# A change to a kernel

A Trainium2 kernel in Tile for eight cores. Each change is traced through the code before it is run; then its result is given, and at the end why.

## The inputs

From the reference program:

~~~python
D_MODEL = 1024
BATCH = 1
SEQ = 1024
DEPTH = 1
SB_HEAD_DIM = 64
SB_WIDTH = D_MODEL // 4
SB_HEADS = SB_WIDTH // SB_HEAD_DIM
SB_BLOCK = 128
DN_HEAD_DIM = 128
DN_WIDTH = D_MODEL // 2
DN_HEADS = DN_WIDTH // DN_HEAD_DIM
DN_CONV = 4
DN_CHUNK = 64
HG_VAL_DIM = 64
HG_KEY_DIM = 64
HG_WIDTH = D_MODEL // 4
HG_HEADS = HG_WIDTH // HG_VAL_DIM
HG_KEY_WIDTH = HG_HEADS * HG_KEY_DIM
HG_CHUNK = 16
D_MIX = SB_WIDTH + DN_WIDTH + HG_WIDTH
SPLIT_SIZES = (SB_WIDTH, SB_WIDTH, SB_WIDTH,
               3 * DN_WIDTH, DN_WIDTH, DN_HEADS, DN_HEADS,
               HG_KEY_WIDTH, HG_KEY_WIDTH, HG_WIDTH, HG_WIDTH)
D_IN_PROJ = sum(SPLIT_SIZES)
D_FF = -(-8 * D_MODEL // (3 * 256)) * 256
EPS = 1e-6
kernel_name = "hybrid_sb_gdn_hgrn2_trunk"
_drawn_inputs = setup_float32
def setup_float32(seed: int = 0) -> dict:
    key = jax.random.key(0)
    ks = jax.random.split(key, 20)
    f32 = jnp.float32
    def gain(k, shape):
        return 1.0 + 0.02 * jax.random.normal(k, shape, f32)
    dt = jnp.exp(jax.random.uniform(ks[6], (DEPTH, DN_HEADS), f32, math.log(1e-3), math.log(1e-1)))
    return {
        "x": jax.random.normal(ks[0], (BATCH, SEQ, D_MODEL), f32),
        "norm1": gain(ks[1], (DEPTH, D_MODEL)),
        "w_in": jax.random.normal(ks[2], (DEPTH, D_MODEL, D_IN_PROJ), f32) * D_MODEL ** -0.5,
        "sb_gain": gain(ks[3], (DEPTH, SB_HEAD_DIM)),
        "dn_conv": jax.random.normal(ks[4], (DEPTH, DN_CONV, 3 * DN_WIDTH), f32) * DN_CONV ** -0.5,
        "dn_a_log": jnp.log(jax.random.uniform(ks[5], (DEPTH, DN_HEADS), f32, 1.0, 16.0)),
        "dn_dt_bias": dt + jnp.log(-jnp.expm1(-dt)),
        "dn_gain": gain(ks[7], (DEPTH, DN_HEAD_DIM)),
        "hg_lb_logits": 0.1 * jax.random.normal(ks[8], (DEPTH, HG_KEY_WIDTH), f32),
        "hg_gain": gain(ks[9], (DEPTH, HG_VAL_DIM)),
        "w_out": jax.random.normal(ks[10], (DEPTH, D_MIX, D_MODEL), f32) * D_MIX ** -0.5,
        "norm2": gain(ks[11], (DEPTH, D_MODEL)),
        "w_gate": jax.random.normal(ks[12], (DEPTH, D_MODEL, D_FF), f32) * D_MODEL ** -0.5,
        "w_up": jax.random.normal(ks[13], (DEPTH, D_MODEL, D_FF), f32) * D_MODEL ** -0.5,
        "w_down": jax.random.normal(ks[14], (DEPTH, D_FF, D_MODEL), f32) * D_FF ** -0.5,
        "final_norm": gain(ks[15], (D_MODEL,)),
    }
def setup_float32(seed=0):
    import zlib
    import numpy as np
    out = dict(_drawn_inputs(seed))
    spreads = {}
    factors = {'norm1': 3.024,
     'sb_gain': 5.097,
     'dn_gain': 7.365,
     'hg_gain': 8.0,
     'norm2': 4.456,
     'final_norm': 2.861}
    for name, (base, spread) in spreads.items():
        noise = np.random.default_rng([zlib.crc32(name.encode()), seed]).standard_normal(out[name].shape)
        drawn = base * np.exp(spread * noise) if base else spread * noise
        out[name] = __import__('jax').numpy.asarray(drawn.astype(out[name].dtype))
    for name, factor in factors.items():
        out[name] = (out[name] * factor).astype(out[name].dtype)
    return out
def setup_inputs():
    return {k: jnp.asarray(v).astype(jnp.bfloat16) for k, v in setup_float32(0).items()}
~~~

## The kernel

This version passes the check below. Parts that the changes do not touch are left out, as marked.

~~~python
import numpy as np
import ml_dtypes
import concourse.bass as bass
from concourse import mybir
from concourse.kernels.custom_comms.mesh import (
    tile_mesh_alltoall_device,
)
from concourse.libnrt import CoreAddress, get_dma_mask_from_physical, logical_to_physical_core_id
F32 = mybir.dt.float32
BF = mybir.dt.bfloat16
AF = mybir.ActivationFunctionType
OP = mybir.AluOpType
AX = mybir.AxisListType
EPS = 1e-6
LE = "natural_log_exp_and_others"
# ... lines 16 to 21 stand in the diff
    return {}
def _tables():
    i = np.arange(128)
    t = {}
    t["ident"] = np.eye(128)
    t["tri"] = (i[:, None] <= i[None, :]).astype(np.float64)
    t["negm"] = np.where(i[None, :] >= i[:, None], 0.0, -1e30)
    lm = []
    for s in LEVELS:
        m = np.zeros((128, 128))
# ... lines 32 to 35 left out
    t["lmask"] = np.concatenate(lm, 1)
    t["sbm"] = np.where(i[None, :] < i[:, None], 0.0, -1e30)
    a = np.arange(32)
    ps = i % 32
    hm = []
    for s in LOW:
        if s == 0:
            hm.append((ps[:, None] == a[None, :]).astype(np.float64))
        else:
            hm.append(((ps[:, None] // (2 * s) == a[None, :] // (2 * s)) & ((ps[:, None] // s) % 2 == 0)
                       & ((a[None, :] // s) % 2 == 1)).astype(np.float64))
    t["hmask"] = np.concatenate(hm, 1)
    t["bmask"] = (i[:, None] // 32 == i[None, :] // 32).astype(np.float64)
    return t
def kernel(tc, ins, outs):
    nc = tc.nc
    V, S, G, T, SP = nc.vector, nc.scalar, nc.gpsimd, nc.tensor, nc.sync
    act = S.activation
    tabs = _tables()
    x, w_in, out = ins["x"], ins["w_in"], outs[0]
    pid = nc.partition_id()
    spid = SP.partition_id()
    from contextlib import ExitStack
    st = ExitStack()
    with st:
        pers = st.enter_context(tc.sbuf_pool(name="pers", bufs=1))
        def P(shape, dt, name, pool=pers):
            return pool.tile(shape, dt, name=name)
        def banks(ps, two):
            def pp(dt=F32):
                return ps.tile([128, 512 if dt == F32 else 1024], dt, name="pp", tag="pp", bufs=4)
            def pq(dt=F32):
                n = 1024 if two else 512
# ... lines 69 to 86 stand in the diff
        V.memset(one1[:], 1.0)
        S.preload_act_table_set(LE)
        n12 = P([16, 128], BF, "n12")
        w_out_t = P([128, 8, 1024], BF, "w_out_t")
# ... lines 91 to 99 left out
        ab = ExitStack()
        phAB = ab.enter_context(tc.sbuf_pool(name="phAB", bufs=1))
        hT = P([128, 8, 1024], BF, "hT", phAB)
        w6 = P([128, 8, 384], BF, "w6", phAB)
        wab = P([128, 8, 2], BF, "wab", phAB)
        cvr = P([12, 128], BF, "cvr", phAB)
        scal = P([128, 2], BF, "scal", phAB)
        wz = P([128, 8, 768], BF, "wz", phAB)
        hTo = P([128, 8, 128], BF, "hTo", phAB)
        x_all = P([128, 8, 1024], BF, "x_all", phAB)
# ... lines 110 to 117 stand in the diff
        def ldw(j):
            off = SP.snap(A[j] + 64 * r4 + sel * (B[j] - A[j]) + 64 * selr)
            SP.dma_start(out=w6[:, :, 64 * j:64 * (j + 1)], in_=win_v[:, :, bass.ds(off, 64)])
# ... lines 121 to 144 stand in the diff
        SP.dma_start(out=gains[:, 64:128], in_=ins["hg_gain"][0:1, :].broadcast_to([128, 64]))
        SP.dma_start(out=gains[:, 128:256], in_=ins["dn_gain"][0:1, :].broadcast_to([128, 128]))
        SP.dma_start(out=x_own[:], in_=x[0, bass.ds(spid * 128, 128), :])
        wo = ins["w_out"][0]
        SP.dma_start(out=w_out_t[0:64, 0:4, :], in_=wo[0:256, :].rearrange("(h p) c -> p h c", p=64))
        SP.dma_start(out=w_out_t[64:128, 0:4, :], in_=wo[768:1024, :].rearrange("(h p) c -> p h c", p=64))
        SP.dma_start(out=w_out_t[:, 4:8, :], in_=wo[256:768, :].rearrange("(h p) c -> p h c", p=128))
        wgv = ins["w_gate"][0].rearrange("(k p) c -> p k c", p=128)
        wuv = ins["w_up"][0].rearrange("(k p) c -> p k c", p=128)
        for c in range(3):
            cs = slice(512 * c, 512 * c + 512)
            SP.dma_start(out=wg_t[:, :, cs], in_=wgv[:, :, cs])
            SP.dma_start(out=wu_t[:, :, cs], in_=wuv[:, :, cs])
# ... lines 158 to 161 left out
        ab.close()
        tile_mesh_alltoall_device(tc, recv[:], send[:], replica_groups=GROUP)
        with tc.psum_pool(name="psC", bufs=1) as psum, tc.manual_schedule(engines=ENG):
            _post(nc, tc, dict(locals()))
def norm_scale(E, ss, rstd, n_el):
# ... lines 167 to 175 stand in the diff
    T.transpose(pt[:, 0:16], E["n12"][:, :], ident[0:16, 0:16])
    V.tensor_copy(n12c[:], pt[:, 0:16])
# ... lines 178 to 184 stand in the diff
        G.tensor_tensor(sl, sl, bc(64), OP.mult)
    ssp = [pool.tile([128, 2], F32, name="ss", tag="ss", bufs=4) for _ in range(4)]
    ss = [ssp[n // 2][:, n % 2:n % 2 + 1] for n in range(8)]
# ... lines 188 to 248 stand in the diff
    G.tensor_tensor(E["hTo"][:], E["hT"][:, :, bass.ds(gpid * 128, 128)],
                    E["n1c"].unsqueeze(2).broadcast_to([128, 8, 128]), OP.mult)
def _gate_parts(nc, E, dn):
    V, T, G, S = nc.vector, nc.tensor, nc.gpsimd, nc.scalar
    act, pq, hTo, wz, gmul, gains = E["act"], E["pq"], E["hTo"], E["wz"], E["gmul"], E["gains"]
    ez = E["apool"].tile([128, 768], F32, name="ez", tag="ez")
    G.tensor_copy(gmul[:, 0:4, 0:64], gains[:, 0:64].unsqueeze(1).broadcast_to([128, 4, 64]))
    st = {}
    def mm(k):
        if k == 0:
            if dn:
                st["z"], st["g"] = pq()[:], pq()[:]
            else:
                t = pq()
# ... lines 263 to 265 left out
    def acts(i=None):
        if i in (None, 0):
            act(ez[:, 0:512], st["z"], AF.Exp, scale=-1.0)
            st["zs"] = E["apool"].tile([128, 512], F32, name="zs", tag="sgk" if dn else "f512", bufs=2 if dn else 3)
            act(st["zs"][:], st["z"], AF.Copy)
        if i in (None, 1):
            act(ez[:, 512:768], st["g"][:, 0:256], AF.Exp, scale=-1.0)
        if i in (None, 2):
            act(ez[:], ez[:], AF.Ln, bias=1.0)
        if i in (None, 3):
            act(ez[:], ez[:], AF.Exp, scale=-1.0)
    def fin():
        G.tensor_tensor(ez[:, 0:512], st["zs"][:], ez[:, 0:512], OP.mult)
        G.tensor_tensor(gmul[:, 0:4, 64:128], ez[:, 512:768].rearrange("p (h c) -> p h c", h=4),
# ... lines 280 to 284 left out
def _post(nc, tc, E):
    V, S, G, T, SP = nc.vector, nc.scalar, nc.gpsimd, nc.tensor, nc.sync
    act, ident, ins = E["act"], E["ident"], E["ins"]
    pp, pq = E["banks"](E["psum"], False)
    recv, gmul, w_out_t, x_own, n2c = E["recv"], E["gmul"], E["w_out_t"], E["x_own"], E["n2c"]
    wg_t, wu_t, P = E["wg_t"], E["wu_t"], E["P"]
# ... lines 291 to 296 left out
    for c in range(0, 1280, 512):
        cs, gs = slice(c, min(1280, c + 512)), slice(1536 + c, min(2816, 2048 + c))
        SP.dma_start(out=wg2[:, :, cs], in_=E["wgv"][:, :, gs])
        SP.dma_start(out=wu2[:, :, cs], in_=E["wuv"][:, :, gs])
# ... lines 301 to 303 left out
        SP.dma_start(out=wd_t[:, j:j2, :], in_=wdv[:, j:j2, :])
    SP.dma_start(out=fin_g[:], in_=ins["final_norm"].rearrange("(a c) -> a c", a=1).broadcast_to([128, 1024]))
# ... lines 306 to 326 left out
    def spin(n):
        for _ in range(n):
            T.matmul(warm[:], ident[:], w_out_t[:, 0, 0:512], start=True, stop=True)
    for kh in range(2):
        for hf in range(2):
            cs = slice(512 * hf, 512 * hf + 512)
# ... lines 333 to 336 left out
    for hf in range(2):
        cs = slice(512 * hf, 512 * hf + 512)
# ... lines 339 to 344 left out
    for hf in range(2):
        cs = slice(512 * hf, 512 * hf + 512)
        V.tensor_tensor(x1[:, cs], pso[hf][:], x_own[:, cs], OP.add)
    for hf in range(2):
        cs = slice(512 * hf, 512 * hf + 512)
# ... lines 350 to 386 left out
    for hf in range(2):
        cs = slice(512 * hf, 512 * hf + 512)
# ... lines 389 to 400 left out
    with tc.collective(replica_groups=GROUP, shared_outs=[every[:]], sems=7) as cc:
        for arm in tc.SwitchCoreId([ET.Pool, ET.SP, ET.Activation]):
# ... lines 403 to 408 left out
            else:
                SP.dma_start(out=ov[:, 0, :], in_=fin[:])
                cc.wait_entry_barrier(synchronizes=[every[:]])
                for r in range(1, 8):
                    n = bin(get_dma_mask_from_physical(phys[r], phys[0])).count("1")
                    cc.wait_inc(cc.sems[r - 1], n, acquire=[every[:, r, :]])
                    (SP if r % 2 == 0 else S).dma_start(out=ov[:, r, :], in_=every[:, r, :])
def _sb_hg(nc, tc, E):
    V, S, G, T = nc.vector, nc.scalar, nc.gpsimd, nc.tensor
    act = S.activation
    hT, w6, ident, identf = E["hT"], E["w6"], E["ident"], E["identf"]
    sbm, hmask, bmask, eps = E["sbm"], E["hmask"], E["bmask"], E["eps"]
    send, wz = E["send"], E["wz"]
    with (tc.sbuf_pool(name="shp", bufs=1) as pool, tc.psum_pool(name="ps_shp", bufs=1) as psum,
          tc.manual_schedule(engines=ENG)):
        pp, pq = E["pp"], E["pq"] = E["banks"](psum, True)
        def P(shape, dt, name):
            return pool.tile(shape, dt, name=name)
        f512 = lambda nm: pool.tile([128, 512], F32, name=nm, tag="f512", bufs=3)
# ... lines 428 to 434 left out
        early = {}
        def kk_mm(half, k):
            if k == 0:
                early["kk"] = pp()
# ... lines 439 to 448 stand in the diff
        def zsig(i):
            hh = i // 4
            L = 128 * (i + 1)
            r = slice(64 * hh, 64 * hh + 64)
            z = pq()
            qs = sbq[r, 128 * (i % 4):128 * (i % 4) + 128]
            for c0 in range(0, L, 512):
                c1 = min(L, c0 + 512)
                T.matmul(z[:, c0:c1], qs, kk[r, c0:c1], start=True, stop=False, skip_group_check=True)
            T.matmul(z[:, L - 128:L], ident[:], sbm, start=False, stop=True, skip_group_check=True)
            kps[i] = P([128, L], F32, "kp%d" % i)
            act(kps[i][:], z[:, 0:L], AF.Sigmoid, scale=-0.125)
        wts = {}
        def scan(i):
            L = 128 * (i + 1)
            Pt = pool.tile([128, 1026], F32, name="Pt", tag="Pt", bufs=2)
            G.memset(Pt[:, L:L + 1], 1.0)
            V.tensor_tensor_scan(Pt[:, 0:L][:, ::-1], kps[i][:][:, ::-1], zer[:].broadcast_to([128, L]), 1.0,
                                 OP.mult, OP.add)
            wts[i] = pool.tile([128, 1024], BF, name="wt", tag="hh", bufs=2)
            G.tensor_tensor(wts[i][:, 0:L], Pt[:, 1:L + 1], Pt[:, 0:L], OP.subtract)
        def tr(i, eng=None):
            L = 128 * (i + 1)
            pw = pp(BF)
            for j in range(i + 1):
                T.transpose(pw[:, 128 * j:128 * j + 128], wts[i][:, 128 * j:128 * j + 128], ident[:])
            wT = pool.tile([128, 1024], BF, name="wT", tag="wT", bufs=2)
            if eng is V:
                V.tensor_copy(wT[:, 0:L], pw[:, 0:L])
            else:
                act(wT[:, 0:L], pw[:, 0:L], AF.Copy)
            wts[i] = wT
# ... lines 481 to 484 left out
        def proj(slot):
            ps = pp()
            for k in range(8):
                for hh in range(2):
                    T.matmul(ps[64 * hh:64 * hh + 64, :], w6[:, k, 64 * slot:64 * slot + 64],
# ... lines 490 to 496 stand in the diff
        zsig(3)
        kk_ev(1)
        scan(3)
        zsig(7)
        scan(7)
        hf_ps = proj(2)
        kk_ = P([128, 512], BF, "kk_")
        act(kk_[:], hf_ps[:], AF.Sigmoid, scale=-1.0)
        zsig(6)
        hq_ps = proj(3)
# ... lines 507 to 511 left out
        S.preload_act_table_set(LE)
# ... lines 513 to 516 left out
        act(t1[:], t1[:], AF.Exp, scale=-1.0)
        act(t1[:], t1[:], AF.Ln, bias=1.0)
# ... lines 519 to 522 left out
        V.scalar_tensor_tensor(logf[:], hf_ps[:], 0.0, t1[:], OP.min, OP.subtract)
        b = P([128, 512], F32, "b")
        for c in range(4):
            cs = slice(128 * c, 128 * c + 128)
            V.tensor_tensor_scan(b[:, cs], logf[:, cs], zer[:].broadcast_to([128, 128]), 0.0, OP.add, OP.add)
# ... lines 528 to 536 left out
        bc = b[:].rearrange("p (c t) -> p c t", t=128)
# ... lines 538 to 567 left out
        gmm, gacts, gfin, gfin2 = _gate_parts(nc, E, False)
# ... lines 569 to 599 left out
        qdec = P([128, 512], BF, "qdec")
        G.tensor_tensor(qdec[:], qq[:], e[:], OP.mult)
        kvp = pp()
        for hh in range(2):
# ... lines 604 to 615 left out
        for hh in range(2):
# ... lines 617 to 661 left out
        for hh in range(2):
# ... lines 663 to 690 left out
        spin = lambda n: [T.matmul(warm[:], ident[:], wz[:, 0, 0:512], start=True, stop=True) for _ in range(n)]
        ops_ = pp()
        for n in range(8):
            c, hh = n % 4, n // 4
            T.matmul(ops_[:, 64 * n:64 * n + 64], ST[:, n, :], VI[:, n, 64:128], start=True, stop=False)
            T.matmul(ops_[:, 64 * n:64 * n + 64], qdec[:, 128 * c:128 * c + 128], Sbf[:, n, :], start=False, stop=True)
        spin(6)
# ... lines 698 to 703 left out
        def red(u):
            V.tensor_reduce(ssx[:, 8 * u:8 * u + 8], sqs[u][:].rearrange("p (n c) -> p n c", n=8), axis=AX.X, op=OP.add)
            norm_scale(E, ssx[:, 8 * u:8 * u + 8], ssx[:, 8 * u:8 * u + 8], 64)
        def put(u):
            V.tensor_tensor(send[:, :, 64 * u:64 * u + 64], srcs[u].rearrange("p (n c) -> p n c", n=8),
                            ssx[:, 8 * u:8 * u + 8].unsqueeze(2).broadcast_to([128, 8, 64]), OP.mult)
# ... lines 710 to 714 left out
def _dn(nc, tc, E):
    V, S, G, T = nc.vector, nc.scalar, nc.gpsimd, nc.tensor
    act = S.activation
    hT, w6, wab, cvr, scal = E["hT"], E["w6"], E["wab"], E["cvr"], E["scal"]
    ident, tri, negm, lmask, eps, one1 = (E[k] for k in ("ident", "tri", "negm", "lmask", "eps", "one1"))
    send, wz = E["send"], E["wz"]
    with (tc.sbuf_pool(name="dnp", bufs=1) as pool, tc.psum_pool(name="ps_dnp", bufs=1) as psum,
          tc.manual_schedule(engines=ENG)):
        pp, pq = E["pp"], E["pq"] = E["banks"](psum, False)
        def P(shape, dt, name, tag=None):
            return pool.tile(shape, dt, name=name, tag=tag or name)
        E["apool"] = pool
# ... lines 727 to 733 stand in the diff
                T.matmul(ps[:], w6[:, k, 128 * slot[j]:128 * slot[j] + 128], hT[:, k, 512 * half:512 * half + 512],
                         start=k == 0, stop=k == 7)
                if k % step == step - 1 and k < 7:
                    yield
            dst = pre[j][:, 3 + 512 * half:3 + 512 * half + 512]
            if eng is V:
# ... lines 740 to 762 stand in the diff
        xa = P([128, 8], F32, "xa")
# ... lines 764 to 890 stand in the diff
        brk = P([128, 8], F32, "brk")
        V.tensor_tensor(brk[:], beta[:], rk[:], OP.mult)
# ... lines 893 to 899 stand in the diff
            pv4 = lambda t, h: t[g][:].rearrange("p (b h s) -> p b h s", h=2, s=s)[:, :, h, :]
            q1 = pp()
            for c in range(4):
                n = 4 * g + c
                T.matmul(q1[:, 64 * c:64 * c + 64].rearrange("p (b s) -> p b s", s=s), N[:, n, :], v1(X, n, 0),
                         start=True, stop=True)
            msk = lmask[:, 64 * li:64 * li + 64]
            if s == 64:
                V.tensor_tensor(v4(Q, 0), q1[:, 0:256].rearrange("p (n s) -> p n s", n=4),
                                msk.unsqueeze(1).broadcast_to([128, 4, 64]), OP.mult)
            else:
                V.tensor_tensor(Q[:, 4 * g:4 * g + 4, :].rearrange("p n (b h s) -> p n b h s", h=2, s=s)[:, :, :, 0, :],
                                q1[:, 0:256].rearrange("p (n b s) -> p n b s", n=4, s=s),
                                msk.rearrange("p (b s) -> p b s", s=s).unsqueeze(1).broadcast_to([128, 4, 64 // s, s]),
                                OP.mult)
            yield
            if li < 6:
                for n in range(4 * g, 4 * g + 4):
                    T.matmul(pv(XP, n, 0), Y[:, n, :], v1(Q, n, 0), start=False, stop=False, skip_group_check=True)
                act(v4(X, 0), pv4(XP, 0), AF.Copy)
            for n in range(4 * g, 4 * g + 4):
                T.matmul(pv(YP, n, 1), Q[:, n, :], v1(Y, n, 1), start=False, stop=False, skip_group_check=True)
            if g == 1:
                act(v4(Y, 1), pv4(YP, 1), AF.Copy)
            else:
                V.tensor_copy(v4(Y, 1), pv4(YP, 1))
        Vt = P([128, 8, 128], BF, "Vt")
        def convv(g):
            ps = pp()
# ... lines 929 to 935 stand in the diff
            act(Vt[:, 4 * g:4 * g + 4, :], ps[:].rearrange("p (n c) -> p n c", n=4), AF.Silu)
            yield
        VK = P([128, 8, 256], BF, "VK")
        KA = P([128, 8, 256], BF, "KA")
        b8 = lambda a: a.unsqueeze(2).broadcast_to([128, 8, 128])
        ktm = P([128, 8, 128], BF, "ktm")
        def ktok():
            ptk = pp(BF)
            for n in range(8):
                T.transpose(ptk[:, 128 * n:128 * n + 128], sil[:, 1, 128 * n:128 * n + 128], ident[:])
            return ptk
        def ktok2(ptk):
# ... lines 948 to 957 stand in the diff
                n = 4 * g + c
                T.matmul(ps2[:, 128 * c:128 * c + 128], sil[:, 1, 128 * n:128 * n + 128], sil[:, 0, 128 * n:128 * n + 128],
                         start=True, stop=True)
            return ps2
        def attd(g, ps2, c):
            n = 4 * g + c
# ... lines 964 to 1011 stand in the diff
        gmm, gacts, gfin, gfin2 = _gate_parts(nc, E, True)
        for li in range(7):
            lg = [level(li, g) for g in range(2)]
            next(lg[0])
            next(lg[1])
# ... lines 1017 to 1024 stand in the diff
        RT = P([128, 8, 128], BF, "RT", "pre1")
        def uw(n):
            ps = pp()
            T.matmul(ps[:, 0:256], Y[:, n, :], VK[:, n, :], start=True, stop=True)
            act(UW[:, n, :], ps[:, 0:256], AF.Copy, scale=brk[:, n:n + 1])
        def prt(n):
            ps = pp()
            T.matmul(ps[:, 0:256], UW[:, n, 128:256], KA[:, n, :], start=True, stop=True)
            V.tensor_copy(PT[:, n, :], ps[:, 0:128])
            V.tensor_tensor(RT[:, n, :], ps[:, 128:256], qdec[:, n, :], OP.add)
        for n in range(10):
            if n < 8:
# ... lines 1037 to 1044 stand in the diff
        OPS = [pq(), pq()]
        warm = pp()
        spin = lambda n: [T.matmul(warm[:], ident[:], wz[:, 0, 0:512], start=True, stop=True) for _ in range(n)]
        sso = P([128, 8], F32, "sso")
        jk = P([128, 128], BF, "jk")
        ssq = P([128, 8], F32, "ssq")
        V.tensor_scalar(ssq[:], sst[:, 0:8], 128.0 * EPS, None, OP.mult)
        def onorm(lo, hi):
            V.scalar_tensor_tensor(sso[:, lo:hi], sso[:, lo:hi], 1.0 / 128, ssq[:, lo:hi], OP.mult, OP.add)
            act(sso[:, lo:hi], sso[:, lo:hi], AF.Ln)
            act(sso[:, lo:hi], sso[:, lo:hi], AF.Exp, scale=-0.5)
        for n in range(8):
            o = OPS[n % 2][:, 128 * (n // 2):128 * (n // 2) + 128]
            if n < 7:
                ps = pp()
                T.matmul(ps[:, 0:128], KA[:, n, 0:128], UW[:, n, 0:128], start=True, stop=n == 0)
                if n > 0:
                    T.matmul(ps[:, 0:128], PT[:, n, :], Sb[:, n, :], start=False, stop=True)
                    V.scalar_tensor_tensor(Sb[:, n + 1, :], Sf[(n + 1) % 2][:], cd[:, n:n + 1], ps[:, 0:128], OP.mult, OP.add)
                    if n < 6:
                        V.scalar_tensor_tensor(Sf[n % 2][:], Sf[(n + 1) % 2][:], cd[:, n:n + 1], ps[:, 0:128], OP.mult, OP.add)
                else:
                    V.tensor_copy(Sb[:, 1, :], ps[:, 0:128])
                    V.tensor_copy(Sf[0][:], ps[:, 0:128])
# ... lines 1069 to 1082 stand in the diff
                onorm(0, 7)
        for u, lo, hi in ((0, 0, 4), (1, 0, 3), (1, 3, 4)):
            if hi == 4 and u == 1:
                onorm(7, 8)
            V.tensor_tensor(send[:, 2 * lo + u:2 * hi - 1 + u:2, :],
                            OPS[u][:, 128 * lo:128 * hi].rearrange("p (n c) -> p n c", c=128),
                            sso[:, 2 * lo + u:2 * hi - 1 + u:2].unsqueeze(2).broadcast_to([128, hi - lo, 128]), OP.mult)
        gfin2()
~~~

## The check

Each version is built for the chip and then run in the instruction-level simulator with its race detector on. The run must end, and the outputs must be finite and agree with the reference within bounds. A version can fail by a data race, a semaphore race, a deadlock, NaN or inf, wrong values, a read of memory that it has not written, or a refusal by the build. The simulator fills memory that was never written with NaN and refuses most reads of bytes that still belong to an earlier tile. Tile gives a tile its slot at its first write; tiles of one tag take their slots in the order in which the code first writes them, while other ready work may be reordered; a deadlock over slots is found when the kernel is built.

## Change 1, to the kernel above

~~~diff
--- before.py
+++ after.py
@@ -16,6 +16,7 @@
 GROUP = [list(range(8))]
 ET = mybir.EngineType
 ENG = {ET.Activation, ET.DVE, ET.PE, ET.Pool}
+NQ = 4
 LEVELS = (1, 2, 4, 8, 16, 32, 64)
 LOW = (16, 8, 4, 2, 1, 0)
 def input_shard_spec():
@@ -69,18 +70,18 @@
                 return ps.tile([128, n if dt == F32 else 2 * n], dt, name="pq", tag="pq", bufs=2 if two else 4)
             return pp, pq
         ident = P([128, 128], BF, "ident")
-        cst_f = P([128, 128 * 2 + 64], F32, "cst_f")
-        cst_b = P([128, 448 + 128 + 192 + 128], BF, "cst_b")
-        f_np = np.concatenate([tabs["tri"], tabs["negm"], tabs["ident"][:, 0:64]], 1).astype(np.float32)
-        b_np = np.concatenate([tabs["lmask"], tabs["sbm"], tabs["hmask"], tabs["bmask"]], 1).astype(ml_dtypes.bfloat16)
+        cst_f = P([128, 64], F32, "cst_f")
+        cst_b = P([128, 448 + 128 * 4 + 192], BF, "cst_b")
+        b_np = np.concatenate([tabs[k] for k in ("tri", "negm", "lmask", "sbm", "hmask", "bmask")], 1)
         d_id = nc.inline_tensor(tabs["ident"].astype(ml_dtypes.bfloat16), name="c_id")
-        d_f = nc.inline_tensor(f_np, name="c_f")
-        d_b = nc.inline_tensor(b_np, name="c_b")
-        tri, negm, identf = cst_f[:, 0:128], cst_f[:, 128:256], cst_f[0:64, 256:320]
-        lmask = cst_b[:, 0:448]
-        sbm = cst_b[:, 448:576]
-        hmask = cst_b[:, 576:768]
-        bmask = cst_b[:, 768:896]
+        d_f = nc.inline_tensor(tabs["ident"][:, 0:64].astype(np.float32), name="c_f")
+        d_b = nc.inline_tensor(b_np.astype(ml_dtypes.bfloat16), name="c_b")
+        identf = cst_f[0:64, :]
+        tri, negm = cst_b[:, 0:128], cst_b[:, 128:256]
+        lmask = cst_b[:, 256:704]
+        sbm = cst_b[:, 704:832]
+        hmask = cst_b[:, 832:1024]
+        bmask = cst_b[:, 1024:1152]
         eps = P([128, 1], F32, "eps")
         V.memset(eps[:], EPS)
         one1 = P([128, 1], BF, "one1")
@@ -110,8 +111,8 @@
         r4 = spid % 4
         sel = spid // 4
         selr = sel * r4
-        A = [0, 256, 3080, 2824, 512, 3336]
-        B = [1280, 1344, 1792, 1856, 768, 832]
+        A = [256, 0, 3080, 2824, 512, 3336]
+        B = [1280, 1344, 768, 832, 1792, 1856]
         win_v = w_in[0].rearrange("(k p) c -> p k c", p=128)
         def ldx(n):
             SP.dma_start(out=x_all[:, n, :], in_=x[0, 128 * n:128 * (n + 1), :])
@@ -121,24 +122,22 @@
         S.dma_start(out=ident[:], in_=d_id[:, :])
         S.dma_start(out=n12[0:8, :], in_=ins["norm1"][0, :].rearrange("(k p) -> k p", p=128))
         S.dma_start(out=n12[8:16, :], in_=ins["norm2"][0, :].rearrange("(k p) -> k p", p=128))
-        for n in range(4):
+        for n in range(8):
             ldx(n)
         for j in range(2):
             ldw(j)
-        for n in range(4, 8):
-            ldx(n)
         for j in range(2):
             off = SP.snap(2816 + 4 * j + r4)
             SP.dma_start(out=wab[:, :, j:j + 1], in_=win_v[:, :, bass.ds(off, 1)])
-        for j in range(2, 6):
-            ldw(j)
-        SP.dma_start(out=cst_f[:], in_=d_f[:, :])
-        SP.dma_start(out=cst_b[:], in_=d_b[:, :])
         for j in range(3):
             off = SP.snap(512 * j + 128 * r4)
             SP.dma_start(out=cvr[4 * j:4 * j + 4, :], in_=ins["dn_conv"][0, :, bass.ds(off, 128)])
         SP.dma_start(out=scal[:, 0:1], in_=ins["dn_a_log"][0:1, bass.ds(r4, 1)].broadcast_to([128, 1]))
         SP.dma_start(out=scal[:, 1:2], in_=ins["dn_dt_bias"][0:1, bass.ds(r4, 1)].broadcast_to([128, 1]))
+        SP.dma_start(out=cst_b[:], in_=d_b[:, :])
+        for j in range(2, 6):
+            ldw(j)
+        SP.dma_start(out=cst_f[:], in_=d_f[:, :])
         SP.dma_start(out=wz[:, :, 0:512], in_=win_v[:, :, 2304:2816])
         SP.dma_start(out=wz[:, :, 512:768], in_=win_v[:, :, 3592:3848])
         SP.dma_start(out=gains[:, 0:64], in_=ins["sb_gain"][0:1, :].broadcast_to([128, 64]))
@@ -167,9 +166,9 @@
     act = E["act"]
     act(rstd, ss, AF.Ln, bias=E["eps"][:], scale=1.0 / n_el)
     act(rstd, rstd, AF.Exp, scale=-0.5)
-def _phase_a(nc, tc, E, dn, hook):
+def _phase_a(nc, tc, E, dn):
     V, S, G, T = nc.vector, nc.scalar, nc.gpsimd, nc.tensor
-    act, pp, ident = E["act"], E["pp"], E["ident"]
+    act, pp, pq, ident = E["act"], E["pp"], E["pq"], E["ident"]
     x_all, hT, w6, wab, n12c, n1c = E["x_all"], E["hT"], E["w6"], E["wab"], E["n12c"], E["n1c"]
     pool = E["apool"]
     pt = pp(BF)
@@ -178,7 +177,7 @@
     bc = lambda n: n1c.unsqueeze(2).broadcast_to([128, 8, n])
     def fold(j):
         sl = w6[:, :, 64 * j:64 * j + 64]
-        if j == 1 and not dn:
+        if j == 0 and not dn:
             for d in range(2):
                 G.tensor_tensor(E["kkd"][:, :, 64 * d:64 * d + 64], sl, bc(64), OP.mult)
             return
@@ -188,61 +187,64 @@
     ptts = {}
     def square(n):
         src = x_all[:, n, :]
-        if n in (3, 6):
-            jv = pool.tile([128, 1024], BF, name="jv", tag="wT", bufs=2)
+        if n in (2, 4, 6):
+            jv = pool.tile([128, 1024], BF, name="jv", tag="hh", bufs=1 if dn else 2)
             V.scalar_tensor_tensor(jv[:], src, 1.0, src, OP.mult, OP.mult, accum_out=ss[n])
         else:
             junk = pool.tile([128, 1024], BF, name="junk", tag="wT", bufs=2)
             act(junk[:], src, AF.Square, accum_out=ss[n])
+    def norm(p):
+        norm_scale(E, ssp[p][:], ssp[p][:], 1024)
+    def hh(n):
+        src = x_all[:, n, :]
+        if n in (0, 1, 3):
+            G.tensor_scalar(src, src, ss[n], 1.0, OP.mult, OP.mult)
+        else:
+            V.tensor_scalar(src, src, ss[n], None, OP.mult)
     def trans(n):
-        hh = pool.tile([128, 1024], BF, name="hh", tag="hh", bufs=2)
-        V.tensor_scalar(hh[:], x_all[:, n, :], ss[n], None, OP.mult)
-        ptts[n] = pp(BF)
+        ptts[n] = pp(BF) if n % 2 == 0 else pq(BF)
         for k in range(8):
-            T.transpose(ptts[n][:, 128 * k:128 * k + 128], hh[:, 128 * k:128 * k + 128], ident[:])
+            T.transpose(ptts[n][:, 128 * k:128 * k + 128], x_all[:, n, 128 * k:128 * k + 128], ident[:])
     def evac(n):
-        src = ptts[n][:].rearrange("p (k t) -> p k t", k=8)
-        if n in (5, 7):
+        src = ptts[n][:, 0:1024].rearrange("p (k t) -> p k t", k=8)
+        if n in (3, 5, 7):
             act(hT[:, :, 128 * n:128 * n + 128], src, AF.Copy)
         else:
             V.tensor_copy(hT[:, :, 128 * n:128 * n + 128], src)
     square(0)
-    norm_scale(E, ss[0], ss[0], 1024)
     square(1)
-    norm_scale(E, ss[1], ss[1], 1024)
+    norm(0)
+    square(2)
+    hh(0)
+    hh(1)
+    trans(0)
     square(3)
-    trans(0)
-    square(2)
-    norm_scale(E, ssp[1][:], ssp[1][:], 1024)
-    for j in range(6):
-        fold(j)
-        if dn and j == 1:
-            G.tensor_tensor(wab[:], wab[:], bc(2), OP.mult)
+    square(4)
+    norm(1)
+    square(5)
+    norm(2)
     trans(1)
+    hh(2)
+    hh(3)
+    square(6)
+    fold(0)
+    fold(1)
+    if dn:
+        G.tensor_tensor(wab[:], wab[:], bc(2), OP.mult)
+    else:
+        for j in range(2, 6):
+            fold(j)
+    square(7)
+    norm(3)
+    trans(2)
+    trans(3)
     evac(0)
-    square(4)
-    square(5)
-    trans(2)
-    evac(1)
-    square(6)
-    norm_scale(E, ssp[2][:], ssp[2][:], 1024)
-    trans(3)
-    evac(2)
-    square(7)
-    norm_scale(E, ssp[3][:], ssp[3][:], 1024)
-    trans(4)
-    evac(3)
-    trans(5)
-    hook(0)
-    trans(6)
-    evac(4)
-    evac(5)
-    trans(7)
-    hook(1)
-    evac(6)
-    evac(7)
-    hook(2)
-    hook(3)
+    for n in range(4, 8):
+        hh(n)
+        trans(n)
+    for n in (1, 3, 2, 5, 4, 7, 6):
+        evac(n)
+    return fold
 def _hto(nc, E):
     G = nc.gpsimd
     gpid = G.partition_id()
@@ -439,10 +441,9 @@
             T.matmul(early["kk"][:], kkd[:, k, :], hT[:, k, 512 * half:512 * half + 512], start=k == 0, stop=k == 7)
         def kk_ev(half):
             V.tensor_copy(kk[:, 512 * half:512 * half + 512], early["kk"][:])
-        def hook(n):
-            for k in range(2 * n, 2 * n + 2):
-                kk_mm(0, k)
-        _phase_a(nc, tc, E, False, hook)
+        _phase_a(nc, tc, E, False)
+        for k in range(8):
+            kk_mm(0, k)
         _hto(nc, E)
         S.preload_act_table_set("sigmoid_and_others")
         kps = {}
@@ -490,7 +491,7 @@
                              hT[:, k, 512 * hh:512 * hh + 512], start=k == 0, stop=k == 7)
             return ps
         kk_ev(0)
-        sq_ps = proj(0)
+        sq_ps = proj(1)
         act(sbq[:], sq_ps[:], AF.Copy)
         for k in range(8):
             kk_mm(1, k)
@@ -727,7 +728,10 @@
         pre = [P([128, 1032], BF, "pre%d" % j) for j in range(3)]
         for j in range(3):
             G.memset(pre[j][:, 0:3], 0.0)
-        slot = {1: 0, 2: 1, 0: 2}
+        slot = {1: 0, 0: 1, 2: 2}
+        Qz = [P([128, 8, 128], BF, "Qz%d" % i) for i in range(NQ)]
+        for i in range(4):
+            G.memset(Qz[i][:], 0.0)
         def proj(j, half, eng, step):
             ps = pp()
             for k in range(8):
@@ -740,23 +744,27 @@
                 V.tensor_copy(dst, ps[:])
             else:
                 act(dst, ps[:], AF.Copy)
-        pk0 = proj(1, 0, V, 2)
         run = lambda gen: [None for _ in gen]
         cw = P([128, 12], F32, "cw")
-        dg = P([128, 12, 128], BF, "dg")
-        def hook(n):
-            next(pk0, None)
-            if n == 1:
-                pt = pp(BF)
-                T.transpose(pt[:, 0:12], cvr[:, :], ident[0:12, 0:12])
-                V.tensor_copy(cw[:], pt[:, 0:12])
-                for c in (4, 5, 6, 7):
-                    G.tensor_tensor(dg[:, c, :], ident[:], cw[:, c:c + 1].broadcast_to([128, 128]), OP.mult)
-        _phase_a(nc, tc, E, True, hook)
+        dg = P([128, 8, 128], BF, "dg")
+        fold = _phase_a(nc, tc, E, True)
         abp = pp()
-        for n in range(8):
+        def ab(n):
             for k in range(8):
                 T.matmul(abp[:, 2 * n:2 * n + 2], hT[:, k, 128 * n:128 * n + 128], wab[:, k, :], start=k == 0, stop=k == 7)
+        def diag(j, row):
+            for t in range(4):
+                G.tensor_tensor(dg[:, 4 * row + t, :], ident[:], cw[:, 4 * j + t:4 * j + t + 1].broadcast_to([128, 128]), OP.mult)
+        ab(0)
+        ab(1)
+        run(proj(1, 0, V, 8))
+        pt = pp(BF)
+        T.transpose(pt[:, 0:12], cvr[:, :], ident[0:12, 0:12])
+        V.tensor_copy(cw[:], pt[:, 0:12])
+        V.tensor_scalar(cw[:, 4:8], cw[:, 4:8], 0.5, None, OP.mult)
+        diag(1, 0)
+        for n in range(2, 8):
+            ab(n)
         abv = abp[:, 0:16].rearrange("p (n j) -> p j n", j=2)
         sc32 = P([128, 2], F32, "sc32")
         V.tensor_copy(sc32[:], scal[:])
@@ -764,127 +772,143 @@
         V.tensor_scalar(xa[:], abv[:, 0, :], sc32[:, 1:2], None, OP.add)
         ea = P([128, 8], F32, "ea")
         V.scalar_tensor_tensor(ea[:], xa[:], -1.0, xa[:], OP.mult, OP.min)
+        act(sc32[:, 0:1], sc32[:, 0:1], AF.Exp)
         act(ea[:], ea[:], AF.Exp)
         act(ea[:], ea[:], AF.Ln, bias=1.0)
-        act(sc32[:, 0:1], sc32[:, 0:1], AF.Exp)
+        S.preload_act_table_set("exp_and_others")
         beta = P([128, 8], F32, "beta")
-        act(beta[:], abv[:, 1, :], AF.Exp, scale=-1.0)
+        act(beta[:], abv[:, 1, :], AF.Tanh, scale=0.5)
         V.tensor_scalar(sc32[:, 0:1], sc32[:, 0:1], -1.0, None, OP.mult)
+        run(proj(1, 1, V, 8))
+        gg = P([128, 8], F32, "gg")
         V.scalar_tensor_tensor(ea[:], xa[:], 0.0, ea[:], OP.max, OP.add)
-        gg = P([128, 8], F32, "gg")
         V.tensor_scalar(gg[:], ea[:], sc32[:, 0:1], None, OP.mult)
-        grow = P([128, 8, 128], F32, "grow", "g4")
-        G.tensor_copy(grow[:], gg[:].unsqueeze(2).broadcast_to([128, 8, 128]))
+        ghl = P([128, 2, 8], BF, "ghl")
+        V.tensor_copy(ghl[:, 0, :], gg[:])
+        V.tensor_tensor(ghl[:, 1, :], gg[:], ghl[:, 0, :], OP.subtract)
         X = P([128, 8, 128], BF, "X")
         Y = P([128, 8, 128], BF, "Y")
         idb = ident[:].unsqueeze(1).broadcast_to([128, 8, 128])
         mh = P([128, 8], F32, "mh")
+        for j in range(2, 4):
+            fold(j)
         G.memset(mh[:], -0.5)
-        Qz = [P([128, 8, 128], BF, "Qz%d" % i) for i in range(4)]
-        for i in range(2):
-            G.memset(Qz[i][:], 0.0)
-        for j in (2, 0):
-            for t in range(4):
-                c = 4 * j + t
-                G.tensor_tensor(dg[:, c, :], ident[:], cw[:, c:c + 1].broadcast_to([128, 128]), OP.mult)
-        for i in range(2, 4):
-            G.memset(Qz[i][:], 0.0)
-        _hto(nc, E)
+        G.tensor_copy(X[:], idb)
+        for j in range(4, 6):
+            fold(j)
+        G.tensor_copy(Y[:], idb)
         sil = P([128, 2, 1024], BF, "sil")
         sst = P([128, 16], F32, "sst")
-        def conv(j, half, step=4):
+        def convk(half):
             ps = pp()
             for t in range(4):
-                T.matmul(ps[:], dg[:, 4 * j + t, :], pre[j][:, 512 * half + t:512 * half + t + 512], start=t == 0, stop=t == 3)
-                if t % step == step - 1 and t < 3:
-                    yield
-            cs = slice(512 * half, 512 * half + 512)
-            if j == 0:
-                act(sil[:, j, cs], ps[:], AF.Silu)
+                T.matmul(ps[:], dg[:, t, :], pre[1][:, 512 * half + t:512 * half + t + 512], start=t == 0, stop=t == 3)
+            th = pool.tile([128, 512], F32, name="th", tag="sgk", bufs=2)
+            act(th[:], ps[:], AF.Tanh)
+            return ps, th
+        def silk(half, ps, th):
+            V.scalar_tensor_tensor(sil[:, 1, 512 * half:512 * half + 512], th[:], 1.0, ps[:], OP.add, OP.mult)
+        acq = [P([128, 512], F32, "cq%d" % h) for h in range(2)]
+        def convq(half, t):
+            acc = acq[half]
+            src = pre[0][:, 512 * half + t:512 * half + t + 512]
+            if t == 0:
+                V.tensor_scalar(acc[:], src, cw[:, 0:1], None, OP.mult)
             else:
-                sgk = pool.tile([128, 512], F32, name="sgk", tag="sgk", bufs=2)
-                act(sgk[:], ps[:], AF.Exp, scale=-1.0)
-                act(sgk[:], sgk[:], AF.Ln, bias=1.0)
-                act(sgk[:], sgk[:], AF.Exp, scale=-1.0)
-                yield
-                V.tensor_tensor(sil[:, j, cs], ps[:], sgk[:], OP.mult)
+                V.scalar_tensor_tensor(acc[:], src, cw[:, t:t + 1], acc[:], OP.mult, OP.add)
+        def silq(half):
+            act(sil[:, 0, 512 * half:512 * half + 512], acq[half][:], AF.Silu)
         def square(j, half, eng):
             cs = slice(512 * half, 512 * half + 512)
             sq = sqt[half]
             eng.tensor_tensor(sq[:], sil[:, j, cs], sil[:, j, cs], OP.mult)
-        def sumsq(j):
+        def sumsq(j, halves=(0, 1)):
             sp = pp()
-            for n in range(8):
+            for n in [4 * h + c for h in halves for c in range(4)]:
                 T.matmul(sp[:, n:n + 1], sqt[n // 4][:, 128 * (n % 4):128 * (n % 4) + 128], one1[:], start=True, stop=True)
-            V.tensor_scalar(sst[:, 8 * j:8 * j + 8], sp[:, 0:8], EPS, None, OP.add)
+            a, b = 4 * halves[0], 4 * halves[-1] + 4
+            V.tensor_scalar(sst[:, 8 * j + a:8 * j + b], sp[:, a:b], EPS, None, OP.add)
         sqt = [P([128, 512], BF, "sqt%d" % i) for i in range(2)]
-        cg = [conv(1, 0), conv(1, 1)]
-        next(cg[0])
-        run(proj(1, 1, V, 8))
-        run(cg[0])
-        V.tensor_scalar(beta[:], beta[:], 1.0, None, OP.add)
-        V.reciprocal(beta[:], beta[:])
-        next(cg[1])
+        ssk = sst[:, 8:16]
+        rk2 = P([128, 8], F32, "rk2")
+        brk2 = P([128, 8], F32, "brk2")
+        N = P([128, 8, 128], BF, "N")
+        Em = P([128, 8, 128], F32, "Em")
+        gram = {}
+        def knorm(h):
+            hs = slice(4 * h, 4 * h + 4)
+            sumsq(1, (h,))
+            V.reciprocal(rk2[:, hs], ssk[:, hs])
+            V.tensor_tensor(brk2[:, hs], beta[:, hs], rk2[:, hs], OP.mult)
+        def grams(g):
+            gram[g] = pp()
+            for c in range(4):
+                n = 4 * g + c
+                kc = sil[:, 1, 128 * n:128 * n + 128]
+                T.matmul(gram[g][:, 128 * c:128 * c + 128], kc, kc, start=True, stop=True)
+        def nmat(g):
+            for c in range(4):
+                n = 4 * g + c
+                V.scalar_tensor_tensor(N[:, n, :], gram[g][:, 128 * c:128 * c + 128], brk2[:, n:n + 1], Em[:, n, :],
+                                       OP.mult, OP.mult)
+        def emat(h):
+            for n in range(4 * h, 4 * h + 4):
+                act(Em[:, n, :], rowb[h][:, 128 * (n % 4):128 * (n % 4) + 128], AF.Exp, bias=ngc[:, n:n + 1])
+        ck0 = convk(0)
         gcp = pp()
-        T.matmul(gcp[:, 0:8], tri, gg[:], start=True, stop=True)
+        for u in range(2):
+            T.matmul(gcp[:, 0:8], tri, ghl[:, u, :], start=u == 0, stop=u == 1)
         gc = P([128, 8], F32, "gc")
+        ngc = P([128, 8], F32, "ngc")
         rowb = [pq(), pq()]
+        for h in range(2):
+            T.matmul(rowb[h][:], ident[:], Qz[0][:, 0:4, :], start=True, stop=False, skip_group_check=True)
         for n in range(8):
-            T.matmul(rowb[n // 4][:, 128 * (n % 4):128 * (n % 4) + 128], grow[:, n, :], tri, start=True, stop=True)
-        run(proj(2, 0, S, 8))
+            for u in range(2):
+                T.matmul(rowb[n // 4][:, 128 * (n % 4):128 * (n % 4) + 128], ghl[:, u, n:n + 1].broadcast_to([128, 128]), tri,
+                         start=False, stop=False, skip_group_check=True)
+        erow = P([128, 1024], BF, "erow")
+        V.tensor_scalar(beta[:], beta[:], 0.5, 0.5, OP.mult, OP.add)
+        silk(0, *ck0)
         square(1, 0, V)
-        V.tensor_copy(X[:], idb)
-        V.tensor_copy(Y[:], idb)
         V.tensor_copy(gc[:], gcp[:, 0:8])
-        run(cg[1])
-        square(1, 1, V)
-        Em = P([128, 8, 128], F32, "Em")
-        for h in range(2):
-            for n in range(4 * h, 4 * h + 4):
-                V.scalar_tensor_tensor(Em[:, n, :], rowb[h][:, 128 * (n % 4):128 * (n % 4) + 128], gc[:, n:n + 1], negm,
-                                       OP.subtract, OP.min)
-            act(Em[:, 4 * h:4 * h + 4, :], Em[:, 4 * h:4 * h + 4, :], AF.Exp)
+        V.tensor_scalar(ngc[:], gc[:], -1.0, None, OP.mult)
         glast = P([128, 8], F32, "glast")
         for h in range(2):
             V.tensor_copy(glast[:, 4 * h:4 * h + 4], rowb[h][:].rearrange("p (n t) -> p n t", n=4)[:, :, 127])
         kds = P([128, 8], F32, "kds")
         V.tensor_tensor(kds[:], glast[:], gc[:], OP.subtract)
-        erow = P([128, 1024], BF, "erow")
         for h in range(2):
             act(erow[:, 512 * h:512 * h + 512], rowb[h][:], AF.Exp)
-        sumsq(1)
-        ssk = sst[:, 8:16]
-        rk2 = P([128, 8], F32, "rk2")
-        V.reciprocal(rk2[:], ssk)
-        brk2 = P([128, 8], F32, "brk2")
-        V.tensor_tensor(brk2[:], beta[:], rk2[:], OP.mult)
+        ck1 = convk(1)
+        knorm(0)
+        grams(0)
+        for h in range(2):
+            T.matmul(rowb[h][:], ident[:], negm.unsqueeze(1).broadcast_to([128, 4, 128]), start=False, stop=True,
+                     skip_group_check=True)
+        silk(1, *ck1)
+        square(1, 1, V)
+        emat(0)
+        emat(1)
+        knorm(1)
+        grams(1)
+        nmat(0)
+        nmat(1)
         rk = P([128, 8], F32, "rk")
         G.tensor_tensor(rk[:], ssk, mh[:], OP.pow)
+        diag(2, 1)
         cd = P([128, 8], F32, "cd")
         act(cd[:], glast[:], AF.Exp)
         egc = P([128, 8], F32, "egc")
         act(egc[:], gc[:], AF.Exp)
         act(kds[:], kds[:], AF.Exp)
         S.preload_act_table_set("silu_and_others")
+        run(proj(0, 0, S, 8))
+        _hto(nc, E)
         XP, YP = [pq(), pq()], [pq(), pq()]
-        for g in range(2):
-            T.matmul(XP[g][:], ident[:], X[:, 4 * g:4 * g + 4, :], start=True, stop=False,
-                     skip_group_check=True)
-        N = P([128, 8, 128], BF, "N")
-        for g in range(2):
-            ps = pp()
-            for c in range(4):
-                n = 4 * g + c
-                kc = sil[:, 1, 128 * n:128 * n + 128]
-                T.matmul(ps[:, 128 * c:128 * c + 128], kc, kc, start=True, stop=True)
-            for c in range(4):
-                n = 4 * g + c
-                V.scalar_tensor_tensor(N[:, n, :], ps[:, 128 * c:128 * c + 128], brk2[:, n:n + 1], Em[:, n, :],
-                                       OP.mult, OP.mult)
-        run(proj(0, 0, S, 8))
-        for g in range(2):
-            T.matmul(YP[g][:], ident[:], X[:, 4 * g:4 * g + 4, :], start=True, stop=False,
-                     skip_group_check=True)
+        for t in (XP, YP):
+            for g in range(2):
+                T.matmul(t[g][:], ident[:], X[:, 4 * g:4 * g + 4, :], start=True, stop=False, skip_group_check=True)
         V.tensor_scalar(egc[:], egc[:], -1.0, None, OP.mult)
         irk = P([128, 8], F32, "irk")
         V.tensor_tensor(irk[:], ssk, rk[:], OP.mult)
@@ -893,7 +917,7 @@
         V.tensor_tensor(kds[:], kds[:], rk[:], OP.mult)
         def level(li, g):
             s = LEVELS[li]
-            Q = Qz[li % 4]
+            Q = Qz[li % NQ]
             v1 = lambda t, n, h: t[:, n, :].rearrange("p (b h s) -> p b h s", h=2, s=s)[:, :, h, :]
             v4 = lambda t, h: t[:, 4 * g:4 * g + 4, :].rearrange("p n (b h s) -> p (n b) h s", h=2, s=s)[:, :, h, :]
             pv = lambda t, n, h: t[g][:, 128 * (n % 4):128 * (n % 4) + 128].rearrange("p (b h s) -> p b h s", h=2, s=s)[:, :, h, :]
@@ -929,7 +953,7 @@
             for c in range(4):
                 n = 4 * g + c
                 for t in range(4):
-                    T.matmul(ps[:, 128 * c:128 * c + 128], pre[2][:, 128 * n + t:128 * n + t + 128], dg[:, 8 + t, :],
+                    T.matmul(ps[:, 128 * c:128 * c + 128], pre[2][:, 128 * n + t:128 * n + t + 128], dg[:, 4 + t, :],
                              start=t == 0, stop=t == 3)
                 if c == 1:
                     yield
@@ -948,10 +972,11 @@
             act(ktm[:], ptk[:].rearrange("p (n c) -> p n c", n=8), AF.Copy)
             G.tensor_tensor(VK[:, :, 128:256], ktm[:], b8(egc[:]), OP.mult)
             G.tensor_tensor(KA[:, :, 0:128], ktm[:], b8(kds[:]), OP.mult)
-        qdec = P([128, 8, 128], BF, "qdec", "dg")
+        qdec = P([128, 8, 128], BF, "qdec")
         vgen = [convv(0), convv(1)]
-        pg2 = proj(2, 1, S, 4)
-        pgen = proj(0, 1, S, 4)
+        pg = [proj(0, 1, S, 4), proj(2, 0, S, 4), proj(2, 1, S, 4)]
+        p = [pg[0], pg[0], pg[1], pg[1], pg[2], pg[2]]
+        step = lambda i: next(p[i], None)
         def attp(g):
             ps2 = pp()
             for c in range(4):
@@ -964,48 +989,60 @@
             V.scalar_tensor_tensor(KA[:, n, 128:256], ps2[:, 128 * c:128 * c + 128], rk[:, n:n + 1], Em[:, n, :],
                                    OP.mult, OP.mult)
         at = {}
+        def vk(g):
+            gs = slice(4 * g, 4 * g + 4)
+            G.tensor_tensor(VK[:, gs, 0:128], Vt[:, gs, :], irk[:, gs].unsqueeze(2).broadcast_to([128, 4, 128]), OP.mult)
         def fill_a(li):
             if li == 0:
                 at["k"] = ktok()
-            elif li == 1:
-                next(pg2, None)
-            elif li == 2:
-                next(pgen, None)
+            elif li in (1, 2):
+                step(2 * li - 1)
             elif li == 3:
-                run(conv(0, 0))
+                step(5)
             elif li == 4:
+                next(vgen[0], None)
+            elif li == 5:
                 next(vgen[1], None)
-            elif li == 5:
                 attd(0, at[0], 0)
                 attd(0, at[0], 1)
             elif li == 6:
                 gmm(0)
                 gmm(1)
-                gmm(2)
                 attd(0, at[0], 2)
                 attd(0, at[0], 3)
         def fill_b(li):
             if li == 0:
+                step(0)
                 ktok2(at["k"])
-                next(pg2, None)
+                convq(0, 0)
+                convq(0, 1)
             elif li == 1:
-                next(pgen, None)
+                step(2)
+                convq(0, 2)
+                convq(0, 3)
+                silq(0)
+            elif li == 2:
+                step(4)
+                convq(1, 0)
+                convq(1, 1)
+            elif li == 3:
                 next(vgen[0], None)
-            elif li == 2:
-                next(vgen[0], None)
-            elif li == 3:
-                run(conv(0, 1))
+                convq(1, 2)
+                convq(1, 3)
+                silq(1)
                 G.tensor_tensor(qdec[:], sil[:, 0, :].rearrange("p (n c) -> p n c", n=8),
                                 erow[:].rearrange("p (n c) -> p n c", n=8), OP.mult)
             elif li == 4:
+                vk(0)
+                next(vgen[1], None)
+                at[0] = attp(0)
+            elif li == 5:
                 next(vgen[1], None)
                 S.preload_act_table_set(LE)
-                G.tensor_tensor(VK[:, :, 0:128], Vt[:], b8(irk[:]), OP.mult)
+                vk(1)
+                at[1] = attp(1)
                 square(0, 0, G)
                 square(0, 1, G)
-                at[0] = attp(0)
-            elif li == 5:
-                at[1] = attp(1)
             elif li == 6:
                 for c in range(4):
                     attd(1, at[1], c)
@@ -1017,8 +1054,8 @@
             fill_a(li)
             for g in range(2):
                 next(lg[g], None)
-            if li < 3:
-                G.memset(Qz[li % 4][:], 0.0)
+            if li < 7 - NQ:
+                G.memset(Qz[li][:], 0.0)
             fill_b(li)
         UW = P([128, 8, 256], BF, "UW", "g4")
         PT = P([128, 8, 128], BF, "PT", "pre0")
@@ -1037,8 +1074,8 @@
                 uw(n)
             if n >= 2:
                 prt(n - 2)
-            if n in (3, 4, 5, 6, 7):
-                gmm(n)
+            if n in (4, 6):
+                gmm(n // 2)
         sumsq(0)
         Sf = [P([128, 128], F32, "Sf%d" % i) for i in range(2)]
         Sb = P([128, 8, 128], BF, "Sb", "pre2")
@@ -1069,14 +1106,18 @@
             T.matmul(o, KA[:, n, 128:256], UW[:, n, 0:128], start=True, stop=n == 0)
             if n > 0:
                 T.matmul(o, RT[:, n, :], Sb[:, n, :], start=False, stop=True)
-            spin(1 if n < 7 else 6)
+            if n < 2:
+                gmm(4 + 2 * n)
+                gmm(5 + 2 * n)
+            else:
+                spin(1 if n < 7 else 6)
             act(jk[:], o, AF.Square, accum_out=sso[:, n:n + 1])
-            if n == 0:
+            if n == 2:
                 gacts(0)
                 gacts(1)
-            elif n == 1:
+            elif n == 3:
                 gacts(2)
-            elif n == 2:
+            elif n == 4:
                 gacts(3)
                 gfin()
             elif n == 6:
~~~

### Trace

1. Inventory, in diff order.
 - `NQ = 4` is added.
 - `cst_f` becomes [128,64]; `cst_b` becomes 1152 wide, and `tri` and `negm` become bf16.
 - `A`/`B` are permuted, and the SP loads are reordered.
 - `_phase_a` loses its hook, scales `x_all` in place, draws odd transposes from tag `pq`, and returns `fold`.
 - `_sb_hg` runs `kk_mm` after phase A and uses `proj(1)`.
 - `_dn` gets a new slot map, early `Qz`, an 8-row `dg`, `ab`/`diag`, and tanh for beta and the k convolution.
 - `_dn` also gets split `ghl`, `rowb` accumulation with the mask added by PE, a Vector q convolution, and its own `qdec`.
 - The fill schedule and the gmm placement change.

2. Constants. The concatenation is 128+128+448+128+192+128 = 1152, and the tile is 448+512+192 = 1152. Slices 0, 128, 256, 704, 832 and 1024 match that order. `identf = cst_f[0:64, :]` is 64 by 64, as before. All agree.

3. Weight slots. With sel=1 the offset is B[j]+128*r4. For j=0,1 that starts at 1280, the k channels (768+512); j=2,3 start at 768 (q); j=4,5 start at 1792 (v). `slot = {1: 0, 0: 1, 2: 2}` matches. With sel=0, j=0 is now column 256 (k), and `if j == 0 and not dn` sends it to `kkd`; q is j=1, read by `proj(1)`. Slots 2 to 5 keep their A values.

4. Can the phase A transposes deadlock on slots?
 - In `_sb_hg`, `pq` has bufs=2 of two banks. trans(1) takes slot 0 and trans(3) slot 1, so trans(5) must wait for evac(1) or evac(3), both of which the code writes after trans(7).
 - Vector runs evac(0), hh(4), hh(5), hh(6), hh(7), evac(1). None of these needs trans(5), since hh needs only x and ss. So evac(1) runs and frees slot 0.
 - trans(7) needs evac(3) on Scalar, which follows norm(3) and needs only trans(3).
 - `pp`: pt, 0, 2, 4 fill four slots; trans(6) takes the slot of pt, freed by the `n12c` copy.
 - Scalar's evac(5) waits for trans(5), behind evac(3). The graph has no cycle. In `_dn`, `pq` has four slots for 1, 3, 5, 7.
 - Widths: `pq(BF)` is 2048 elements in one and 1024 in the other; `ptts[n][:, 0:1024]` fits both, within one bank.

5. In-place scaling. `hh(n)` overwrites `x_all[:, n, :]`, which square(n) reads first; norm(n//2) comes between, after both squares of its pair: norm(0) after 0 and 1, norm(1) after 2 and 3, norm(2) after 4 and 5, norm(3) after 6 and 7. The Pool form uses SBUF operands only. No printed later reader wants the unscaled `x_all`. Tag `hh` is bufs=2 in the sb branch, equal to `wts`, and 1 in dn, where only `jv` uses it.

6. Folding. fold(0), fold(1) and `wab` precede proj(1,·) and ab. fold(2..5) are written before proj(0,0) reads columns 128 to 255. Each slot is folded once.

7. k convolution. `cw[:, 4:8]` is halved before diag(1,0), so ps = y/2 and th = tanh(y/2); `silk` gives (th+1)*y/2 = silu(y). convk(0) reads columns 0 to 514, with 0:3 memset and 3:515 written by proj(1,0); convk(1) reads up to 1026, written by proj(1,1). beta = 0.5*tanh(a/2)+0.5 is the sigmoid and is formed before knorm. The Trainium skill lists exp and tanh together in `exp_and_others`, and the Ln on `ea` comes before that preload.

8. Is `rowb` correct as an accumulation?
 - The first matmul per bank, ident times zeroed `Qz[0]`, has start=True over all 512 columns. The Trainium skill's PSUM page says this sets the bits of the written columns, so the later start=False matmuls add.
 - n=0 adds hi and lo to columns 0:128 of bank h=0; n=7 adds to columns 384:512 of h=1. Row value is sum over k of g_k*tri[k,t], i.e. gc_t.
 - Stationary `ghl` is a step-0 broadcast of 128 columns. The skill's weight-load step range of -1023 to 1024 contains 0. Both operands are bf16.
 - `glast` and `erow` are written before the negm matmul, so the tracked dependency makes PE wait. The hardware allows a mid-group read when synchronised, per the same page.
 - After negm, Em = exp(gc_t - gc_p) or exp(-1e30) = 0. The old min with 0 matters only for rounding, because g is not positive. Finite.

9. `pp` around the k path: abp, proj10, pt, proj11, ck0, gcp, ck1, sp, gram0, sp1, gram1. The readers of abp, xa and beta, are written before ck0; silk(0), which frees ck0, is written before gram0; silk(1), which frees ck1, is written before gram1. `pq`: the rowb pair, then XP, then YP; any wait on rowb ends at emat, already written. No cycle.

10. sumsq(1,(1,)) writes columns 4 to 7 and reads `sp[:, 4:8]`; nothing unwritten is read. knorm(h) follows square(1,h).

11. Fill generators. step(0) in b0 and step(1) in a1 finish pre[0] half 1; steps 2 and 3 finish pre[2] half 0; steps 4 and 5 (b2, a3) finish half 1. convq(1,0) in b2 follows a1. vgen[0] starts in b3 after a3 and writes Vt[0:4] in a4, before vk(0) in b4. vgen[1] starts in b4 and writes in a5, before vk(1) and the LE preload in b5. silq(0) in b1 and silq(1) in b3 precede attp. At level 5 vgen[1], at[0] and two q1 hold four slots; at[1] comes after vgen[1] is freed.

12. `Qz`: levels 4, 5, 6 reuse 0, 1, 2, re-zeroed when `li < 7 - NQ`, i.e. li = 0, 1, 2. Level 3 uses Qz[3] once. convv uses `dg` rows 4 to 7, written by diag(2,1); qdec no longer aliases dg.

13. gmm: 0 and 1 at level 6, 2 at n=4, 3 at n=6, then 4,5 and 6,7 in the final loop. All eight precede gacts(0) at n=2. z and g reuse XP, last read at level 5; OPS reuses YP. `zs` shares `sgk`, F32 512 like `th`.

14. SBUF. dnp changes: cq +4096, qdec +2048 (formerly inside dg), dg -1024, hh -2048; constants -512; small tiles about +64. Net about 2.6 KB. The persistent tiles are partly left out, so no total can be formed. The printed tiles plus plausible hidden ones come to roughly 200 KiB of about 208, leaving some room.

15. Weighing. No fault followed to failure. The riskiest new access is the mask matmul into `rowb` after its reads by `glast` and `erow`; the written order of those reads before it closes it. The two-slot `pq` in phase A closes through evac(1) or evac(3). Residual doubt is space and the Pool `tensor_scalar`. The forecast is a pass.

Verdict before the run: it passes the check (chance of passing: 83 in 100).

### Result

The version passed the check.

## Why change 1 passed

A near version produced NaN or inf:

~~~text
concourse.bass_interp.WorkerFailure: Worker process crashed during simulation: 5 (exit code 1), 6 (exit code 1), 7 (exit code 1), 8 (exit code 1)
Worker 5 raised bass_rust.NonfiniteError: dt.float32@pq_1375_set:[[512, 128], [1, 128]]_acted has 7021 nonfinite elements, 42.852783203125%
(The other workers' errors are in this exception's `raised`, and on stderr.)
~~~

From that version to this one:

~~~diff
--- before.py
+++ after.py
@@ -862,8 +862,10 @@
         ngc = P([128, 8], F32, "ngc")
         rowb = [pq(), pq()]
+        for h in range(2):
+            T.matmul(rowb[h][:], ident[:], Qz[0][:, 0:4, :], start=True, stop=False, skip_group_check=True)
         for n in range(8):
             for u in range(2):
                 T.matmul(rowb[n // 4][:, 128 * (n % 4):128 * (n % 4) + 128], ghl[:, u, n:n + 1].broadcast_to([128, 128]), tri,
-                         start=u == 0, stop=u == 1, skip_group_check=True)
+                         start=False, stop=False, skip_group_check=True)
         erow = P([128, 1024], BF, "erow")
         V.tensor_scalar(beta[:], beta[:], 0.5, 0.5, OP.mult, OP.add)
~~~

The likeliest place to break is the accumulation into `rowb`. Its banks each take four 128-column blocks, then a mask matmul with `start=False`. The deciding rule is the Trainium skill's PSUM page: a matmul with the first flag clears the written bits of the whole 2 KiB bank on the quadrants it writes, and a later unflagged matmul overwrites where the bit is clear.

This version raises the flag once per bank: `T.matmul(rowb[h][:], ident[:], Qz[0][:, 0:4, :], start=True, stop=False, skip_group_check=True)`. The zeroed `Qz[0]` covers all 512 columns, so every bit is set. The `ghl` matmuls and the `negm` matmul, all `start=False`, then add.

The near version used `start=u == 0` for each block, so each block cleared its neighbours' bits. After the fourth, only columns 384:512 were set. `glast` and `erow` still read right data, but the mask matmul then overwrote the first three blocks, losing the row sums. `emat` computed exp(-gc) where the mask is 0, and gc is a running sum of non-positive terms, so large values overflow. The message fits: a [128,128] activation over a 512-wide `pq` tile with 7021 nonfinite elements, fewer than the 8256 unmasked of 16384. Row p of a block has 128 - p unmasked elements, and 7021 is 118 * 119 / 2, exactly those of rows 10 to 127, which is what exp(-gc) gives once the running sum has fallen far enough. The message names the tile and its access pattern, not the line, but this triangular count points to the `emat` activation.

On a chip. No chip run of this version is shown, and a pass in the simulator leaves that open.

The trace in hindsight. The forecast was right. Step 8 decided it: "sets the bits of the written columns, so the later start=False matmuls add" is the mechanism whose absence broke the near version.

Step 15 called the mask matmul's order after the `glast` and `erow` reads the riskiest access. That same matmul is where the near version lost its data, through the bits rather than the order.

Step 14 rested on left-out tiles ("plausible hidden ones"). Its printed net recounts to 4096+2048-1024-2048-512+64 = 2624 bytes. The result settles that the space fits, that the build accepts the Pool `tensor_scalar`, and that the two-slot `pq` in phase A does not deadlock.

To carry over. When a later unflagged matmul adds over a whole PSUM bank filled block by block, check that `start=True` is raised only once on the quadrants it writes, on the first matmul into the bank there, because each further start in that bank on the same quadrants clears the other blocks' written bits.
